# A change to a kernel

A Trainium2 kernel in raw Bass. Each change is traced through the code before it is run; then its result is given, and at the end why.

## The inputs

From the reference program:

~~~python
D_MODEL = 1024
BATCH = 1
SEQ = 256
DEPTH = 2
GRID_W = 64
WIN_H_MAX = 8
WIN_W = 16
COL_BLOCK = 16
COL_SLAB = 32
NA_HEADS = 8
NA_HEAD_DIM = 64
NA_WIDTH = NA_HEADS * NA_HEAD_DIM
GLA_HEADS = 4
GLA_DK = 64
GLA_DV = 128
GLA_QK_WIDTH = GLA_HEADS * GLA_DK
GLA_V_WIDTH = GLA_HEADS * GLA_DV
GLA_GATE_RANK = 16
GLA_TAU = 16.0
GLA_CHUNK = 64
MIX_WIDTH = NA_WIDTH + GLA_V_WIDTH
IN_SPLITS = (NA_WIDTH, NA_WIDTH, NA_WIDTH,
             GLA_QK_WIDTH, GLA_QK_WIDTH,
             GLA_V_WIDTH, GLA_V_WIDTH,
             GLA_GATE_RANK, GLA_GATE_RANK)
IN_WIDTH = sum(IN_SPLITS)
D_FF = 2816
EPS = 1e-6
NEG_INF = -1e30
D_MIX = D_MODEL
HEAD_DIM = 64
FOX_WIDTH = D_MIX // 4
DIL_WIDTH = D_MIX // 4
HGRN_WIDTH = D_MIX // 2
FOX_HEADS = FOX_WIDTH // HEAD_DIM
DIL_HEADS = DIL_WIDTH // HEAD_DIM
HGRN_EXPAND = 128
HGRN_HEADS = HGRN_WIDTH // HGRN_EXPAND
HGRN_VDIM = HGRN_WIDTH // HGRN_HEADS
HGRN_FDIM = HGRN_HEADS * HGRN_EXPAND
HGRN_CHUNK = 64
Q_BLOCK = 128
def setup_inputs(seed=0):
    out = dict(first_inputs(seed))
    for name, value in second_inputs(seed + 1).items():
        if name != "x":
            out[name + "_2"] = value
    return out
def setup_inputs(seed=0):
    import zlib
    import numpy as np
    out = dict(_drawn_inputs(seed))
    spreads = {}
    factors = {'ffn1_norm': 3.252,
     'na_gain': 2.78,
     'b_gate_f': 3.546,
     'b_gate_b': 3.711,
     'gla_gain': 5.325,
     'ffn2_norm': 5.462,
     'ffn1_norm_2': 4.959,
     'mix_norm_2': 3.894,
     'hgrn_lower_bounds_2': 33.114,
     'hgrn_out_norm_2': 27.297,
     'ffn2_norm_2': 5.774,
     'final_norm_2': 8.327}
    for name, (base, spread) in spreads.items():
        noise = np.random.default_rng([zlib.crc32(name.encode()), seed]).standard_normal(out[name].shape)
        drawn = base * np.exp(spread * noise) if base else spread * noise
        out[name] = jnp.asarray(drawn.astype(out[name].dtype))
    for name, factor in factors.items():
        out[name] = (out[name] * factor).astype(out[name].dtype)
    return out
~~~

## The kernel

This version passes the check below. Parts that the changes do not touch are left out, as marked.

~~~python
import numpy as np
import concourse.bass as bass
from concourse import mybir
from contextlib import ExitStack
F32 = mybir.dt.float32
F32R = mybir.dt.float32r
BF16 = mybir.dt.bfloat16
I32 = mybir.dt.int32
U8 = mybir.dt.uint8
ALU = mybir.AluOpType
ACT = mybir.ActivationFunctionType
AX = mybir.AxisListType
P = 128
T = 256
D = 1024
KC = D // P
FF = 2816
GROUPS = FF // 256
LAYERS = 2
# ... lines 20 to 26 left out
MIX = [MIX1, MIX2]
# ... lines 28 to 30 left out
SPAN_AFTER = [{i + 3: i for i in range(9)}, {i + 4: i for i in range(9)}]
ITEM_AFTER = [{4: 0, 5: 1, 6: 2, 7: 3, 8: 4, 9: 5, 10: 6, 11: 7}, {6: 0, 7: 1, 8: 2, 10: 3, 11: 4, 12: 5, 13: 6}]
# ... lines 33 to 36 left out
SPLIT_ORDER = [list(range(14)) + [15, 14], list(range(18))]
SLOT_USES = [[2 * FFN_USES[s] + m.count(s) for s in range(3)] for m in MIX_SLOTS]
PCOLS = {"ffn1": (0, 8), "mix": (8, 8), "ffn2": (16, 8), "ogain": (24, 4), "rgain": (28, 4), "bias": (32, 4)}
PN = 36
# ... lines 41 to 48 left out
OUT_PAIRS = [2, 3, 0, 1]
def build(nc, stream0, stream1, stream2, xt, params, final_gain, code_w, gate_w, forget_w, rpb,
          lower, positions, forget_bias, c_square, c_level, c_col, c_att, c_freq, c_sel, c_reset, out):
    ctx = ExitStack()
    with ctx:
# ... lines 54 to 63 left out
        h_hi = sb("h_hi", [P, KC, T], F32R)
        h_lo = sb("h_lo", [P, KC, T], F32R)
        scratch = sb("scratch", [P, 2, 512])
# ... lines 67 to 69 left out
        square = sb("square", [P, 2, P])
        ident, ones = square[:, 0, :], square[:, 1, :]
# ... lines 72 to 76 left out
        par_all = sb("par_all", [P, 2 * LAYERS, PN])
        par = sb("par", [P, PN])
        fgain = sb("fgain", [P, 2, KC])
        freq = sb("freq", [P, 1])
        eps = sb("eps", [P, 1])
        lb = sb("lb", [P, LAYERS, 4])
# ... lines 83 to 108 left out
        dec = part(6144, 4, T)
# ... lines 110 to 113 left out
        qk2, qks2 = part(10240, 2, 4, T), part(12288, 2, 4, T)
# ... lines 115 to 121 left out
        bank = [ctx.enter_context(nc.psum_tensor(f"bank{i}", [P, 512], F32)) for i in range(8)]
        PB, PD, PX = bank[0:2], bank[2:6], bank[6:8]
        first_loaded, level_ready = sem("first_loaded"), sem("level_ready")
# ... lines 125 to 133 left out
        rs_ready, h_ready, hhi_ready, hlo_ready = sem("rs_ready"), sem("h_ready"), sem("hhi_ready"), sem("hlo_ready")
# ... lines 135 to 142 left out
        nsq, nms, nrs = sem("nsq"), sem("nms"), sem("nrs")
# ... lines 144 to 152 left out
        def mix_use(b, L, i):
            s = MIX_SLOTS[b][i]
            return s, use(b, L, s, FFN_USES[s] + MIX_SLOTS[b][:i].count(s))
        def ffn_use(b, L, j, kind, g):
            first, last = isinstance(g, int) and g == 0, isinstance(g, int) and g == GROUPS - 1
            if kind == "gate":
                s, off = (1, 0) if first else (0, g - 1)
            elif kind == "up":
                s, off = (2, 0) if first else (1, g)
            else:
                s, off = (0, GROUPS - 1) if last else (2, g + 1)
# ... lines 164 to 178 left out
        def _(sp):
            def load(s, n):
# ... lines 181 to 185 left out
                sp.dma_start(raw[s][:, bass.ds(place, 1), :], streams[s][bass.ds(unit, 1), :, :].rearrange("a p n -> p a n"))\
# ... lines 187 to 198 left out
            for b in range(2):
                with sp.Fori(0, LAYERS) as L:
                    ffn(b, L, 0)
                    for i in range(len(MIX[b]) + UNITS_OUT):
                        load(*mix_use(b, L, i))
                    ffn(b, L, 1)
            sp.wait_ge(x_ready, 4 * 14 + 4)
            sp.dma_start(out, x[:, :, :]).then_inc(stored, 16)
            sp.wait_ge(stored, 16)
        @block.gpsimd
# ... lines 209 to 233 stand in the diff
                pool.wait_ge(heads_done, L + 1)
                pool.dma_start(cw[:, :, :], code_w[bass.ds(L, 1), :, :, :].rearrange("a p k c -> p (a k) c"))\
                    .then_inc(small_loaded, 16)
                pool.dma_start(gw[0:32, :], gate_w[bass.ds(L, 1), :, :].rearrange("a p c -> p (a c)"))\
                    .then_inc(small_loaded, 16)
                for qr in range(2):
                    for hd in range(8):
                        row = rpb[bass.ds((L * 8 + hd) * 465 + (5 - qr) * 31 - 48, 1)]
                        src = bass.AP(tensor=row.tensor, offset=row.offset, ap=[[1, 64], [31, 6], [1, 64]])
                        pool.dma_start(bias_t[64 * qr:64 * qr + 64, hd, :, :], src).then_inc(bias_loaded, 16)
# ... lines 244 to 249 left out
            with pool.Fori(0, LAYERS) as L:
                pool.wait_ge(heads_done, L + LAYERS + 1)
                pool.dma_start(fw[:, :, :], forget_w[bass.ds(L, 1), :, :, :].rearrange("a p k c -> p (a k) c"))\
                    .then_inc(small_loaded, 16)
                pool.dma_start(fbias[:, :], forget_bias[bass.ds(L, 1), :, :].rearrange("a p c -> p (a c)"))\
                    .then_inc(small_loaded, 16)
        @block.tensor
        def _(pe):
            mm = nc.tensor.matmul
            def ready(s, n):
                pe.wait_ge(lo_done[s], n + RAW + 1)
            def column_unit(dst, s, token_major, first_norm=None):
                hi, lo = w_hi[s], w_lo[s]
                for c in range(2):
                    for k in range(KC):
                        if first_norm is not None and c == 0 and k % 2 == 0:
                            pe.wait_ge(hlo_ready, 4 * first_norm + k // 2 + 1)
                        o = dst[:, c * T:(c + 1) * T]
                        if token_major:
                            tok = slice(c * P, (c + 1) * P)
                            w = slice(k * 256, (k + 1) * 256)
                            trio = [(h_hi[:, k, tok], hi[:, w]), (h_hi[:, k, tok], lo[:, w]), (h_lo[:, k, tok], hi[:, w])]
                        else:
                            w = slice(k * 256 + c * P, k * 256 + (c + 1) * P)
                            trio = [(hi[:, w], h_hi[:, k, :]), (hi[:, w], h_lo[:, k, :]), (lo[:, w], h_hi[:, k, :])]
                        for j, (a, r) in enumerate(trio):
                            last = mm(o, a, r, start=(k == 0 and j == 0), stop=(k == KC - 1 and j == 2))
                return last
            def row_unit(s, chunks_hi, chunks_lo, final=False):
                for k in range(2):
                    for c in range(KC):
                        w = slice(k * D + c * P, k * D + (c + 1) * P)
                        o = PD[c // 2][:, (c % 2) * T:(c % 2 + 1) * T]
                        for j, (a, r) in enumerate(((w_hi[s], chunks_hi[:, k, :]), (w_hi[s], chunks_lo[:, k, :]), (w_lo[s], chunks_hi[:, k, :]))):
                            last = mm(o, a[:, w], r, start=False, stop=final and k == 1 and j == 2 and c % 2 == 1)
                return last
            def clear_accumulators():
                for d in PD:
                    mm(d[:, :], zero[:, :], square[:, :, :].rearrange("p a b -> p (a b)").bitcast(BF16), start=True, stop=False)
            def mean_square(nn, bank=PX[0]):
                for k in range(KC):
                    if k % 2 == 0:
                        pe.wait_ge(sq_ready, 4 * nn + k // 2 + 1)
                    last = mm(bank[:, 0:T], ones, h[:, k, :], start=(k == 0), stop=(k == KC - 1))
                last.then_inc(ms_ready, 1)
            def ffn(b, L, j):
# ... lines 296 to 309 left out
                gate(PX, 0, split_no(b, L, 2 * j))
                mean_square(nn, PD[0])
                up(PX, 0)
# ... lines 313 to 323 left out
            def span_step(b, L, t):
# ... lines 325 to 329 left out
                src = (qk1, qk2)[b] if kind == "diag" else (qks1, qks2)[b]
                for j in range(2):
                    if b == 1 and kind == 128 and j == 1:
                        continue
                    for hd in range(4):
                        if b == 0:
                            rows, ch = slice(64 * (hd % 2), 64 * (hd % 2) + 64), hd // 2
                        else:
                            rows, ch = slice(0, P), hd
                        tt = 1 - j if kind == 128 else j
                        o, at = (hd % 2, 2 * j + hd // 2) if b == 0 else (j, hd)
                        last = mm(PD[o][:, at * P:(at + 1) * P], src[rows, 1, ch, j * P:(j + 1) * P],
                                  src[rows, 0, ch, tt * P:(tt + 1) * P], start=True, stop=True)
                last.then_inc(span_ready, 1)
            def recurrence_out(b, L):
                pe.wait_ge(span_copied, len(STEPS) * (layer_no(b, L) + 1))
                for hd in range(4):
# ... lines 347 to 349 left out
                    if b == 0:
                        mm(o[:, at:at + T], v0, decay_A[:, 0, hd, :], start=True, stop=False)
                        last = mm(o[:, at:at + T], v1, decay_A[:, 1, hd, :], start=False, stop=True)
                    else:
                        mm(o[:, at:at + P], v0, decay_A[:, 0, hd, 0:P], start=True, stop=True)
                        mm(o[:, at + P:at + T], v0, decay_A[:, 0, hd, P:T], start=True, stop=False)
                        last = mm(o[:, at + P:at + T], v1, decay_A[:, 1, hd, P:T], start=False, stop=True)
                last.then_inc(o_ready, 1)
            def recurrence_norm(b, L):
                pe.wait_ge(max_ready, 8 * layer_no(b, L) + 8)
                pe.wait_ge(o_sq, layer_no(b, L) + 1)
                for i in range(2):
                    last = mm(PX[i][:, :], ones, dec[:, 2 * i:2 * i + 2, :], start=True, stop=True)
                last.then_inc(o_ms, 1)
            def scores(b, L, i):
# ... lines 365 to 372 left out
                q = slice(tile * P, (tile + 1) * P)
                for e in range(2):
                    rows = slice(64 * e, 64 * e + 64)
                    fox = b == 1 and hp < 2
                    o = PX[e]
                    last = mm(o[:, 0:T], aq[rows, hp, q], ak[rows, hp, :], start=True, stop=not fox)
                    if fox:
                        hd = 2 * hp + e
                        mm(o[:, 0:T], sel[:, hd:hd + 1].to_broadcast((4, P)), fc[:, 1, :], start=False, stop=False)
                        last = mm(o[:, 0:T], fc[:, 0, q], sel[:, hd:hd + 1].to_broadcast((4, T)), start=False, stop=True)
                last.then_inc(score_ready, 1)
            def transposes(b, L, i):
                no = 8 * layer_no(b, L) + i
                pe.wait_ge(p_ready, no + 1)
                if i >= 1:
                    pe.wait_ge(pt_copied, no)
                for n in range(4):
                    last = nc.tensor.transpose(PD[2][:, n * P:(n + 1) * P], scratch[:, i % 2, n * P:(n + 1) * P], ident)
                last.then_inc(pt_ready, 1)
            def heads(b, L, i):
# ... lines 393 to 397 left out
                for e in range(2):
                    for kt in range(2):
                        last = mm(PD[3][64 * e:64 * e + 64, 0:P], av[:, kt, hp * P + 64 * e:hp * P + 64 * e + 64],
                                  pT[:, i % 2, (2 * e + kt) * P:(2 * e + kt + 1) * P], start=(kt == 0), stop=(kt == 1))
                last.then_inc(head_ready, 1)
            def mixing(b, L):
# ... lines 404 to 410 left out
                for k in range(KC):
                    last = mm(PX[1][0:width, 0:T], w[:, k, :], h[:, k, :], start=(k == 0), stop=(k == KC - 1))
                last.then_inc(code_ready, 1)
                for i, name in enumerate(MIX[b]):
                    s, n = mix_use(b, L, i)
                    ready(s, n)
                    if i >= 2:
                        pe.wait_ge(evicted, unit_no(b, L, i) - 1)
                    column_unit(PB[i % 2], s, name in TOKEN_MAJOR, split_no(b, L, 1) if i == 0 else None).then_inc(used[s], 1)
                    if b == 0 and i == 0:
                        pe.wait_ge(code_copied, L + 1)
                        for c in range(4):
# ... lines 423 to 435 stand in the diff
                            heads(b, L, item - 1)
                    elif b == 1 and i == ROTATE_AFTER:
                        transposes(b, L, 2)
                        pe.wait_ge(max_ready, 8 * layer_no(b, L) + 3)
                        pe.wait_ge(evicted, unit_no(b, L, i) + 1)
                        for n in range(2):
                            mm(PX[n][:, :], rot_m[:, :], (aq, ak)[n][:, 2:4, :], start=True, stop=True).then_inc(rot_ready, 1)
                        heads(b, L, 2)
                pe.wait_ge(evicted, unit_no(b, L, len(MIX[b])))
                recurrence_out(b, L)
                if b == 1:
                    transposes(b, L, 6)
                    scores(b, L, 7)
                    heads(b, L, 6)
# ... lines 450 to 461 stand in the diff
                    s, n = mix_use(b, L, len(MIX[b]) + i)
                    ready(s, n)
                    row_unit(s, h_hi[:, 2 * pair:2 * pair + 2, :], h_lo[:, 2 * pair:2 * pair + 2, :], final=i == 3).then_inc(used[s], 1)
            for s in range(3):
                pe.sem_inc(used[s], 1)
            pe.wait_ge(const_set, 2)
            pe.wait_ge(first_loaded, 16 * N_FIRST)
            for b in range(2):
# ... lines 470 to 475 left out
        def _(act):
            fn = nc.scalar.activation
            def split(s, n):
                act.wait_ge(raw_ready[s], 16 * n + 32)
                act.wait_ge(used[s], n + 1)
                fn(w_hi[s][:, :], raw[s][:, bass.ds(n % RAW, 1), :].rearrange("p a n -> p (a n)"), ACT.Copy).then_inc(hi_done[s], 1)
            def norm(nn, mixing_no=None):
# ... lines 483 to 486 left out
                rsqrt(rs[:, :], PX[0][:, 0:T], 1.0 / D).then_inc(rs_ready, 1)
                if mixing_no is not None:
                    for k in range(4):
                        act.wait_ge(h_ready, 4 * mixing_no + k + 1)
                        fn(h_hi[:, 2 * k:2 * k + 2, :], h[:, 2 * k:2 * k + 2, :], ACT.Copy).then_inc(hhi_ready, 1)
            def rsqrt(dst, src, scale):
                fn(dst, src, ACT.Ln, bias=eps[:, :], scale=scale)
                act.drain()
                return fn(dst, dst, ACT.Exp, scale=-0.5)
            def ffn(b, L, j):
                nn = norm_no(b, L, 2 * j)
                if j == 0:
                    split(*ffn_use(b, L, j, "gate", 0))
                    act.wait_ge(layer_par, layer_no(b, L) + 1)
                for k in range(4):
                    act.wait_ge(x_ready, 4 * nn + k + 1)
                    for c in range(2 * k, 2 * k + 2):
                        ins = fn(h_hi[:, c, :], x[:, c, :], ACT.Copy, scale=gain(("ffn1", "ffn2")[j], c))
                    ins.then_inc(hhi_ready, 1)
                for k in range(4):
                    fn(h[:, 2 * k:2 * k + 2, :], x[:, 2 * k:2 * k + 2, :], ACT.Square).then_inc(sq_ready, 1)
                if j == 0:
                    split(*ffn_use(b, L, j, "up", 0))
                split(*ffn_use(b, L, j, "gate", 1))
                split(*ffn_use(b, L, j, "up", 1))
                act.wait_ge(ms_ready, nn + 1)
                rsqrt(rs[:, :], PD[0][:, 0:T], 1.0 / D).then_inc(rs_ready, 1)
                def gate_exp(g):
                    act.wait_ge(gate_ready, ffn_no(b, L, j, g) + 1)
                    act.wait_ge(a_ready, ffn_no(b, L, j, g) + 1)
                    fn(gate_e, scratch[:, 0, :], ACT.Exp, scale=-1.0).then_inc(eg_ready, 1)
                def gated_hi(g):
# ... lines 519 to 522 left out
                    fn(act_hi[:, :, :].rearrange("p a b -> p (a b)"), scratch[:, 1, :], ACT.Copy).then_inc(ahi_ready, 1)
                gate_exp(0)
                gated_hi(0)
                split(*ffn_use(b, L, j, "down", 0))
                with act.Fori(2, GROUPS) as g:
                    gate_exp(g - 1)
                    split(*ffn_use(b, L, j, "gate", g))
                    split(*ffn_use(b, L, j, "up", g))
                    gated_hi(g - 1)
                    split(*ffn_use(b, L, j, "down", g - 1))
                gate_exp(GROUPS - 1)
                split(*ffn_use(b, L, j, "down", GROUPS - 1))
                gated_hi(GROUPS - 1)
            def evict(b, L, i):
                name = MIX[b][i]
                slot, n = mix_use(b, L, i)
                act.wait_ge(used[slot], n + 2)
                src = PB[i % 2][:, :]
                kind, half = name[:2], int(name[2]) if len(name) > 2 else 0
                two = src.rearrange("p (c t) -> p c t", c=2)
                pair, cols = slice(2 * half, 2 * half + 2), slice(256 * half, 256 * half + 256)
                scale = 0.125 if kind in ("nq", "gq", "fq", "dq") else 1.0
                if kind == "nq":
                    for c in range(2):
                        dst = aq[:, 2 * half + c, :]
                        rev = bass.AP(tensor=dst.tensor, offset=dst.offset + 63, ap=[dst.ap[0], [64, 4], [-1, 64]])
                        ins = fn(rev, src[:, c * T:(c + 1) * T].rearrange("p (r c) -> p r c", c=64), ACT.Copy, scale=scale)
                    ins.then_inc(evicted, 1)
                    return
                if kind in ("gr", "hq"):
                    fn(sig_tmp[b][:, pair, :], two, ACT.Exp, scale=-1.0)
                if kind == "hg":
                    fn(rg[:, pair, :], two, ACT.Exp, scale=-1.0).then_inc(evicted, 1)
                    return
                dst = {"nk": ak[:, pair, :], "gr": rg[:, pair, :], "nv": av[:, :, cols], "gv": rv[:, :, cols],
# ... lines 558 to 560 left out
                       "hq": qk2[:, 0, pair, :], "hf": qk2[:, 1, pair, :]}[kind]
                fn(dst, two, ACT.Copy, scale=scale).then_inc(evicted, 1)
# ... lines 563 to 574 left out
            def span_exp(b, L, t):
                act.wait_ge(d_ready, (len(STEPS) - 1) * layer_no(b, L) + t)
                fn(dec[:, :, :], dec[:, :, :], ACT.Exp, scale=(1 / 16, 1.0)[b]).then_inc(e_ready, 1)
            def recurrence_squares(b, L):
                act.wait_ge(o_ready, layer_no(b, L) + 1)
                for i in range(2):
                    ins = fn(dec[:, 2 * i:2 * i + 2, :].rearrange("p a b -> p (a b)"), PD[i][:, :], ACT.Square)
                ins.then_inc(o_sq, 1)
            def recurrence_rs(b, L):
                act.wait_ge(o_ms, layer_no(b, L) + 1)
                for i in range(2):
                    fn(cum[:, 2 * i:2 * i + 2, :].rearrange("p a b -> p (a b)"), PX[i][:, :], ACT.Ln, bias=eps[:, :], scale=1.0 / P)
                act.drain()
                fn(cum[:, :, :], cum[:, :, :], ACT.Exp, scale=-0.5).then_inc(o_rs, 1)
            def mixing(b, L):
                lno = layer_no(b, L)
                nn = norm_no(b, L, 1)
                nunits = len(MIX[b])
                for i in range(2):
                    split(*mix_use(b, L, i))
                norm(nn, lno)
                split(*mix_use(b, L, 2))
                act.wait_ge(code_ready, lno + 1)
                if b == 0:
                    fn(codes[0:32, :], PX[1][0:32, 0:T], ACT.Copy).then_inc(code_copied, 1)
                else:
                    softplus(scratch[0:4, 0, 0:T], fc[:, 0, :], LAYERS + 2 * L)
                def softmax(i):
                    no = 8 * lno + i
                    act.wait_ge(max_ready, no + 1)
                    for e in range(2):
                        fn(scratch[:, i % 2, e * T:(e + 1) * T], scratch[:, i % 2, e * T:(e + 1) * T], ACT.Exp,
                           bias=stat[:, i % 2, e:e + 1], accum_out=stat[:, i % 2, 2 + e:3 + e])
                    act.drain().then_inc(exp_ready, 1)
                def copy_pt(i):
                    no = 8 * lno + i
                    act.wait_ge(pt_ready, no + 1)
                    if i >= 2:
                        act.wait_ge(head_ready, no - 1)
                    fn(pT[:, i % 2, :], PD[2][:, :], ACT.Copy).then_inc(pt_copied, 1)
                def copy_head(i):
                    hp, tile = i // 2, i % 2
                    no = 8 * lno + i
                    act.wait_ge(head_ready, no + 1)
                    dst = h[:, hp, tile * P:(tile + 1) * P]
                    if b == 0:
                        rev = bass.AP(tensor=dst.tensor, offset=dst.offset + 63, ap=[dst.ap[0], [64, 2], [-1, 64]])
                        fn(rev, PD[3][:, 0:P].rearrange("p (r c) -> p r c", c=64), ACT.Copy).then_inc(head_copied, 1)
                    else:
                        fn(dst, PD[3][:, 0:P], ACT.Copy).then_inc(head_copied, 1)
                def split_mixed(k):
                    act.wait_ge(mix_ready, 4 * lno + k + 1)
# ... lines 627 to 638 stand in the diff
                        act.drain()
# ... lines 640 to 649 stand in the diff
                        copy_pt(2)
                        copy_head(2)
                    if i + 1 in SPAN_AFTER[b] and SPAN_AFTER[b][i + 1] == 0:
                        span_exp(b, L, 1)
# ... lines 654 to 659 stand in the diff
                    sigmoid(rg[:, :, :]).then_inc(sig_ready, 1)
                recurrence_squares(b, L)
                if b == 1:
                    copy_pt(6)
                    copy_head(6)
                    softmax(7)
                recurrence_rs(b, L)
                copy_pt(7)
                copy_head(7)
                for k in range(2):
                    split_mixed(k)
# ... lines 671 to 683 stand in the diff
            act.add_instruction(mybir.InstLoadActFuncSet(name=nc.get_next_instruction_name(), act_func_set_id=EXP_LN_SET, ins=[], outs=[]))
            act.wait_ge(lb_step, 1)
            fn(lbt[:, 0:2, :], lbt[:, 0:2, :], ACT.Exp).then_inc(lb_step, 1)
            act.wait_ge(lb_step, 3)
            fn(lb_all[:, :, 0, :], lb_all[:, :, 0, :], ACT.Ln, scale=2.0 ** 40)
            fn(lb_all[:, :, 1, :], lb_all[:, :, 2, :], ACT.Ln).then_inc(lb_step, 1)
            act.wait_ge(const_set, 2)
            for b in range(2):
                with act.Fori(0, LAYERS) as L:
# ... lines 693 to 696 left out
        @block.vector
        def _(dve):
            v = nc.vector
            tt, ts, stt = v.tensor_tensor, v.tensor_scalar, v.scalar_tensor_tensor
            def wide(ap, *shape):
                return ap.to_broadcast(shape)
            def split(s, n):
                dve.wait_ge(hi_done[s], n + 1)
                tt(w_lo[s][:, :], raw[s][:, bass.ds(n % RAW, 1), :].rearrange("p a n -> p (a n)"), w_hi[s][:, :].bitcast(F32),
# ... lines 706 to 719 stand in the diff
                    two = x[:, 2 * k:2 * k + 2, :].rearrange("p a b -> p (a b)")
                    stt(two, PD[k][:, :], scale, two, ALU.mult, ALU.add).then_inc(x_ready, 1)
            def ffn(b, L, j):
                nn = norm_no(b, L, 2 * j)
                if j == 0:
                    split(*ffn_use(b, L, j, "gate", 0))
                for k in range(4):
                    dve.wait_ge(hhi_ready, 4 * split_no(b, L, 2 * j) + k + 1)
                    for c in range(2 * k, 2 * k + 2):
                        ins = stt(h_lo[:, c, :], x[:, c, :], gain(("ffn1", "ffn2")[j], c), h_hi[:, c, :].bitcast(F32),
                                  ALU.mult, ALU.subtract)
                    ins.then_inc(hlo_ready, 1)
                if j == 0:
                    split(*ffn_use(b, L, j, "up", 0))
                def two(ap):
                    return ap.rearrange("p (c t) -> p c t", c=2)
                rs2 = wide(rs[:, None, :], P, 2, T)
                def scaled_gate(banks, g):
                    s, n = ffn_use(b, L, j, "gate", g)
                    dve.wait_ge(used[s], n + 2)
                    tt(two(scratch[:, 0, :]), two(banks[0][:, :]), rs2, ALU.mult).then_inc(gate_ready, 1)
                def gated(banks, g):
                    dve.wait_ge(eg_ready, ffn_no(b, L, j, g) + 1)
                    ts(gate_e, gate_e, 1.0, None, ALU.add)
                    tt(two(scratch[:, 0, :]), two(scratch[:, 0, :]), rs2, ALU.mult)
# ... lines 745 to 747 left out
                    tt(gate_e, gate_e, scratch[:, 0, :], ALU.mult)
# ... lines 749 to 751 left out
                    tt(scratch[:, 1, :], gate_e, banks[1][:, :], ALU.mult).then_inc(a_ready, 1)
                def gated_lo(g):
                    dve.wait_ge(ahi_ready, ffn_no(b, L, j, g) + 1)
                    tt(act_lo[:, :, :].rearrange("p a b -> p (a b)"), scratch[:, 1, :],
                       act_hi[:, :, :].rearrange("p a b -> p (a b)").bitcast(F32), ALU.subtract).then_inc(alo_ready, 1)
                split(*ffn_use(b, L, j, "gate", 1))
                split(*ffn_use(b, L, j, "up", 1))
                dve.wait_ge(rs_ready, nn + 1)
                scaled_gate(PX, 0)
                gated(PX, 0)
                gated_lo(0)
                split(*ffn_use(b, L, j, "down", 0))
                with dve.Fori(2, GROUPS) as g:
                    scaled_gate(PB, g - 1)
                    gated(PB, g - 1)
                    split(*ffn_use(b, L, j, "gate", g))
                    split(*ffn_use(b, L, j, "up", g))
                    gated_lo(g - 1)
                    split(*ffn_use(b, L, j, "down", g - 1))
# ... lines 771 to 773 left out
                split(*ffn_use(b, L, j, "down", GROUPS - 1))
                if j == 0:
                    for i in range(2):
                        split(*mix_use(b, L, i))
                update(*ffn_use(b, L, j, "down", GROUPS - 1), 0.5)
            def halves(ap, m):
                w = ap.rearrange("p c (n two m) -> p (c n) two m", two=2, m=m)
                return w[:, :, 0, :], w[:, :, 1, :]
            def less(dst, a, r):
                shape = tuple(dst.shape)
                a = a if tuple(a.shape) == shape else wide(a, *shape)
                r = r if tuple(r.shape) == shape else wide(r, *shape)
                return tt(dst, a, r, ALU.subtract)
            def chunk(ap, c):
                return ap[:, :, 64 * c:64 * c + 64]
            def span_decay(b, L, t):
                m = STEPS[t]
                fq, fk = (dec[:, 0:2, :], dec[:, 2:4, :]) if b == 0 else (dec[:, :, :], dec[:, :, :])
# ... lines 792 to 810 left out
                else:
                    def add(dst, a, r):
                        return tt(dst, a, wide(r, *dst.shape), ALU.add)
# ... lines 814 to 823 left out
            def span_scale(b, L, t):
# ... lines 825 to 829 left out
                if b == 0:
                    tt(qks1.rearrange("p a b t -> p (a b t)"), qk1.rearrange("p a b t -> p (a b t)"),
                       dec[:, :, :].rearrange("p a t -> p (a t)"), ALU.mult).then_inc(qks_ready, 1)
                else:
                    m = STEPS[t]
                    tt(halves(qks2[:, 0, :, :], m)[1], halves(qk2[:, 0, :, :], m)[1], halves(dec[:, :, :], m)[1], ALU.mult)
                    tt(halves(qks2[:, 1, :, :], m)[0], halves(qk2[:, 1, :, :], m)[0], halves(dec[:, :, :], m)[0], ALU.mult)\
                        .then_inc(qks_ready, 1)
            def span_copy(b, L, t):
# ... lines 839 to 842 left out
                for n in range(2):
                    if b == 1 and kind == 128 and n == 1:
                        continue
                    if b == 0:
                        swap = kind == 128
                        base = decay_A[:, 0, n, P if swap else 0:T]
                        dst = bass.AP(tensor=base.tensor, offset=base.offset,
                                      ap=[base.ap[0], [4 * T - P if swap else 4 * T + P, 2], [2 * T, 2], [1, P]])
                        src = PD[n][:, :].rearrange("p (j h t) -> p j h t", j=2, h=2)
                        spread = lambda m: wide(m[:, None, None, :], P, 2, 2, P)
                    else:
                        tile = 1 - n if kind == 128 else n
                        dst = decay_A[:, n, :, tile * P:(tile + 1) * P]
                        src = PD[n][:, :].rearrange("p (h t) -> p h t", h=4)
                        spread = lambda m: wide(m[:, None, :], P, 4, P)
                    if kind == "diag":
                        ins = tt(dst, src, spread(ident), ALU.mult)
                    elif kind == 128:
                        ins = v.tensor_copy(dst, src)
                    else:
                        ins = v.copy_predicated(dst, spread(level[:, b, MASKED.index(kind), :]), src)
                ins.then_inc(span_copied, 1)
                dve.drain()
            def scans(rows, src, dst):
                for c in range(4):
                    v.tensor_tensor_scan(dst[:, c, :], reset[:, :], src[:, c, :], 0.0, ALU.mult, ALU.add)
                dve.drain()
                v.tensor_copy(tot[:, :, 0:4], dst.rearrange("p c (n t) -> p c n t", t=64)[:, :, :, 63])
                dve.drain()
                tt(tot[:, :, 4:5], tot[:, :, 0:1], tot[:, :, 1:2], ALU.add)
            def gates(b, L):
                tmp = qks1.rearrange("p a b t -> p (a b) t")
                dve.wait_ge(z_ready, L + 1)
                for c in range(4):
                    ts(dec[:, c, :], PD[c // 2][:, (c % 2) * T:(c % 2 + 1) * T], gain("bias", c), None, ALU.add)
                dve.drain().then_inc(logit_ready, 1)
                dve.wait_ge(softplus_ready, L + 1)
                stt(dec[:, :, :], dec[:, :, :], 0.0, tmp, ALU.min, ALU.subtract)
                dve.drain()
                scans(4, dec, cum)
                tt(cum[:, 2:4, :], cum[:, 2:4, :], dec[:, 2:4, :], ALU.subtract)
                dve.drain()
            def forget_sums(L):
                z, t = fc[:, 0, :], scratch[0:4, 0, 0:T]
                dve.wait_ge(code_ready, LAYERS + L + 1)
                dve.wait_ge(small_loaded, 32 * (LAYERS + L + 1))
                v.memset(fc[:, 1, :], 1.0)
                ts(z, PX[1][0:4, 0:T], fbias[:, :], None, ALU.add).then_inc(logit_ready, 1)
                dve.wait_ge(softplus_ready, LAYERS + 2 * L + 1)
                stt(z, z, 0.0, t, ALU.min, ALU.subtract)
                dve.drain()
                v.tensor_tensor_scan(t, fc[:, 1, :], z, 0.0, ALU.mult, ALU.add)
                dve.drain()
# ... lines 896 to 902 stand in the diff
                dve.wait_ge(softplus_ready, LAYERS + 2 * L + 2)
                stt(dec[:, :, :], z, 0.0, dec[:, :, :], ALU.min, ALU.subtract)
                dve.drain()
                tt(z, dec[:, :, :], z, ALU.subtract)
                tt(dec[:, :, :], dec[:, :, :], wide(lbs[:, 1, :, None], P, 4, T), ALU.add)
                dve.drain()
                tt(mx, dec[:, :, :], wide(lbs[:, 0, :, None], P, 4, T), ALU.max)
# ... lines 910 to 915 stand in the diff
                dve.drain()
                scans(4, mx, cum)
                dve.drain()
            def recurrence_out(b, L):
                lno = layer_no(b, L)
                dve.wait_ge(sig_ready, L + 1 if b == 0 else 2 * L + 4)
                if b == 0:
                    tt(rg[:, :, :], rg[:, :, :], sig_tmp[0], ALU.mult)
                    dve.drain()
# ... lines 925 to 931 left out
                for k in range(2):
                    tt(h[:, 4 + 2 * k:6 + 2 * k, :], h[:, 4 + 2 * k:6 + 2 * k, :], rg[:, 2 * k:2 * k + 2, :], ALU.mult)\
                        .then_inc(mix_ready, 1)
            def mixed_lo(lno, k):
                dve.wait_ge(mixhi_ready, 4 * lno + k + 1)
                two = slice(2 * OUT_PAIRS[k], 2 * OUT_PAIRS[k] + 2)
                tt(h_lo[:, two, :], h[:, two, :], h_hi[:, two, :].bitcast(F32), ALU.subtract).then_inc(mixlo_ready, 1)
            def mixing(b, L):
                lno = layer_no(b, L)
                nunits = len(MIX[b])
                dve.wait_ge(level_ready, 1)
                norm(norm_no(b, L, 1), split_no(b, L, 1), "mix")
                split(*mix_use(b, L, 2))
                def rotate(L):
                    for i in range(2):
                        dve.wait_ge(rot_ready, 2 * L + i + 1)
                        y, t = (aq, ak)[i][:, 2:4, :], scratch[:, 1, :].rearrange("p (c t) -> p c t", c=2)
                        tt(t, PX[i][:, :].rearrange("p (c t) -> p c t", c=2), wide(cos_sin[:, 1:2, :], P, 2, T), ALU.mult)
                        tt(y, y, wide(cos_sin[:, 0:1, :], P, 2, T), ALU.mult)
                        dve.drain()
                        tt(y, y, t, ALU.add).then_inc(rot_done, 1)
                        dve.drain()
                def masked(i):
# ... lines 955 to 957 left out
                    sc = scratch[:, i % 2, :].rearrange("p (e k) -> p e k", e=2)
                    if i >= 2:
                        dve.wait_ge(pt_ready, no - 1)
                    for e in range(2):
# ... lines 962 to 965 left out
                        tt(sc[:, e, :], PX[e][:, 0:T], extra, ALU.add)
# ... lines 967 to 970 left out
                def normalise(i):
                    no = 8 * lno + i
                    dve.wait_ge(exp_ready, no + 1)
                    v.reciprocal(stat[:, i % 2, 2:4], stat[:, i % 2, 2:4])
                    dve.drain()
                    for e in range(2):
                        sc = scratch[:, i % 2, e * T:(e + 1) * T]
                        ins = ts(sc, sc, stat[:, i % 2, 2 + e:3 + e], None, ALU.mult)
                    ins.then_inc(p_ready, 1)
# ... lines 980 to 989 stand in the diff
                        tt(qk2[:, 0, :, :], qk2[:, 0, :, :], sig_tmp[1], ALU.mult)
                        dve.drain()
                    t = SPAN_AFTER[b].get(i, 99)
                    if i + 1 in SPAN_AFTER[b] and SPAN_AFTER[b][i + 1] == 0:
                        dve.wait_ge(evicted, unit_no(b, L, (1, 3)[b]) + 1)
                        span_scale(b, L, 0)
                        span_decay(b, L, 1)
                    if t < len(STEPS):
                        span_copy(b, L, t)
                    item = ITEM_AFTER[b].get(i)
                    if item is not None:
                        if item == 0:
                            if b == 0:
                                dve.wait_ge(bias_masked, L + 1)
                            else:
                                dve.wait_ge(mask2_loaded, 16)
                        masked(item)
                    elif b == 1 and i == ROTATE_AFTER:
                        rotate(L)
                    if t + 1 < len(STEPS):
                        span_scale(b, L, t + 1)
# ... lines 1011 to 1016 stand in the diff
                    masked(7)
                    normalise(7)
                recurrence_out(b, L)
# ... lines 1020 to 1025 stand in the diff
                            ins = stt(h[:, c, :], h[:, c, :], gain("ogain", c), rs[:, :], ALU.mult, ALU.mult)
                        ins.then_inc(mix_ready, 1)
                else:
                    dve.wait_ge(head_copied, 8 * lno + 8)
                    dve.sem_inc(mix_ready, 2)
# ... lines 1031 to 1037 stand in the diff
            for s in range(3):
                dve.sem_inc(lo_done[s], RAW)
                dve.sem_inc(raw_ready[s], 16)
            dve.sem_inc(a_ready, 1)
            dve.sem_inc(heads_done, 1)
            dve.wait_ge(first_loaded, 16 * N_FIRST)
            posf, ang, turns = scratch[:, 0, T:2 * T], scratch[:, 1, 0:T], scratch[:, 1, T:2 * T]
            v.tensor_copy(posf, scratch[:, 0, 0:T].bitcast(I32))
            dve.drain()
            ts(ang, posf, freq[:, :], None, ALU.mult)
# ... lines 1048 to 1052 left out
            ts(turns, turns, ROUND, None, ALU.subtract)
# ... lines 1054 to 1066 left out
            tt(lbt[:, 2, :], lb[:, 0, :], lb[:, 1, :], ALU.max)
            dve.drain()
            tt(lbt[:, 0:2, :], lb[:, :, :], wide(lbt[:, 2:3, :], P, 2, 4), ALU.subtract).then_inc(lb_step, 1)
            dve.wait_ge(lb_step, 2)
            tt(lbt[:, 2, :], lbt[:, 0, :], lbt[:, 1, :], ALU.add)
# ... lines 1072 to 1074 left out
            tt(lbt[:, 0:2, :], lbt[:, 0:2, :], wide(lbt[:, 3:4, :], P, 2, 4), ALU.mult)
            dve.drain()
            tt(lbt[:, 2, :], lbt[:, 0, :], lbt[:, 1, :], ALU.add)
            dve.drain()
            tt(lb[:, 0, :], lbt[:, 0, :], lbt[:, 0, :], ALU.subtract)
            tt(lb[:, 1, :], lbt[:, 2, :], lbt[:, 0, :], ALU.subtract)
            dve.drain()
            ts(lb[:, :, :], lb[:, :, :], 0.0, 1.0 - 1e-6, ALU.max, ALU.min)
            dve.drain()
            ts(lb_all[:, :, 2, :], lb[:, :, :], -1.0, 1.0, ALU.mult, ALU.add)
            ts(lb_all[:, :, 0, :], lb[:, :, :], 1e-30, None, ALU.max).then_inc(lb_step, 1)
            dve.wait_ge(lb_step, 4)
            ts(lb_all[:, :, 0, :], lb_all[:, :, 0, :], float(40 * np.log(2.0)), None, ALU.subtract)
# ... lines 1088 to 1090 left out
            for b in range(2):
                with dve.Fori(0, LAYERS) as L:
                    v.tensor_copy(par[:, :], par_all[:, bass.ds(layer_no(b, L), 1), :].rearrange("p a n -> p (a n)"))
                    if b == 1:
                        v.tensor_copy(lbs[:, :, :].rearrange("p a b -> p (a b)"),
                                      lb_all[:, bass.ds(L, 1), :, :].rearrange("p a b c -> p (a b c)"))
# ... lines 1097 to 1107 left out
N_FIRST, N_CONSTS = 5, 6
# ... lines 1109 to 1111 left out
def constants():
# ... lines 1113 to 1122 left out
    c["c_square"] = sq
# ... lines 1124 to 1148 left out
    c["c_freq"] = np.where(j < 16, f[j % 8], 0.0).astype(np.float32)[:, None]
# ... lines 1150 to 1161 left out
        for L in range(LAYERS):
# ... lines 1163 to 1180 left out
def kernel(**inputs):
# ... lines 1182 to 1192 left out
        for L in range(LAYERS):
# ... lines 1194 to 1200 left out
    arrays["params"] = np.ascontiguousarray(np.stack(pars, 1))
# ... lines 1202 to 1209 left out
    arrays["lower"] = np.ascontiguousarray(np.stack([per_part(i["hgrn_lower_bounds_2"][L]) for L in range(LAYERS)], 1))
    arrays["positions"] = np.ascontiguousarray(i["positions_2"].reshape(1, T))
# ... lines 1212 to 1219 left out
~~~

## The check

Each version is built for the chip and then run in the instruction-level simulator with its race detector on. The run must end, and the outputs must be finite and agree with the reference within bounds. A version can fail by a data race, a semaphore race, a deadlock, NaN or inf, wrong values, a read of memory that it has not written, or a refusal by the build. The simulator fills memory that was never written with NaN and refuses most reads of bytes that still belong to an earlier tile. The race detector takes semaphore waits and drains, with what follows from them, as order. Queue order serves between TensorE's matmuls and transposes, except in the row-tile case below; on another engine it does not order a compute instruction's write after an earlier compute instruction's read, whatever the distance. It also counts as data races, when nothing orders them, two engines on one PSUM bank and 32-partition quadrant, reads included; two matmuls from different row tiles of one tiling mode into one bank and quadrant; and two Pool instructions in which different Q7 cores both read or both write the same 16 partitions, the cores being counted from each operand's start partition. A wait on an engine's compute instruction covers its earlier compute instructions. Most reads of SBUF or PSUM bytes last written under another tensor's name are refused, padding included.

## Change 1, to the kernel above

~~~diff
--- before.py
+++ after.py
@@ -209,25 +209,17 @@
         def _(pool):
             pool.memset(zero[:, :], 0.0).then_inc(const_set, 1)
             pool.memset(eps[:, :], EPS).then_inc(const_set, 1)
-            n = [0, 0]
-            def first(dst, src):
-                pool.dma_start(dst, src).then_inc(first_loaded, 16)
-                n[0] += 1
+            n = [0]
             def const(dst, src):
                 pool.dma_start(dst, src).then_inc(consts_loaded, 16)
-                n[1] += 1
-            first(scratch[:, 0, 0:T].bitcast(I32), bass.AP(tensor=positions.tensor, offset=0, ap=[[0, P], [1, T]]))
-            first(freq[:, :], c_freq)
-            first(lb[:, :, :], lower)
-            first(par_all[:, :, :], params)
-            first(square[:, :, :], c_square[:, 0:2, :])
+                n[0] += 1
             const(rot_m[:, :], c_square[:, 2, :])
             const(level_int.bitcast(I32), c_level.rearrange("p a b c -> p (a b c)"))
             const(reset[:, :], c_reset)
             const(fgain[:, :, :], final_gain)
             const(col_mask[:, :], c_col)
             const(sel[:, :], c_sel)
-            assert n == [N_FIRST, N_CONSTS]
+            assert n[0] == N_CONSTS
             pool.wait_ge(consts_loaded, 16 * N_CONSTS)
             pool.tensor_copy(level[:, :, :, :].rearrange("p a b c -> p (a b c)"), level_int.bitcast(I32)).then_inc(level_ready, 1)
             with pool.Fori(0, LAYERS) as L:
@@ -423,13 +415,13 @@
                             last = mm(PD[c // 2][:, (c % 2) * T:(c % 2 + 1) * T], gw[0:32, c * P:(c + 1) * P], codes[0:32, :],
                                       start=True, stop=True)
                         last.then_inc(z_ready, 1)
+                    item = ITEM_AFTER[b].get(i)
+                    before = item is not None and item >= 1 and not (b == 1 and item == 3)
+                    if before:
+                        transposes(b, L, item - 1)
                     if i in SPAN_AFTER[b]:
                         span_step(b, L, SPAN_AFTER[b][i])
-                    item = ITEM_AFTER[b].get(i)
                     if item is not None:
-                        before = item >= 1 and not (b == 1 and item == 3)
-                        if before:
-                            transposes(b, L, item - 1)
                         pe.wait_ge(evicted, unit_no(b, L, i) + 1)
                         scores(b, L, item)
                         if before:
@@ -450,12 +442,12 @@
                 recurrence_norm(b, L)
                 transposes(b, L, 7)
                 heads(b, L, 7)
-                if b == 0:
-                    pe.wait_ge(nsq, L + 1)
-                    for c in range(4):
-                        last = mm(PX[0][:, 0:T], ones, dec[:, c, :], start=(c == 0), stop=(c == 3))
-                    last.then_inc(nms, 1)
                 for i, pair in enumerate(OUT_PAIRS):
+                    if b == 0 and i == 1:
+                        pe.wait_ge(nsq, L + 1)
+                        for c in range(4):
+                            last = mm(PX[0][:, 0:T], ones, dec[:, c, :], start=(c == 0), stop=(c == 3))
+                        last.then_inc(nms, 1)
                     pe.wait_ge(mixlo_ready, 4 * layer_no(b, L) + i + 1)
                     if i == 0:
                         clear_accumulators()
@@ -627,12 +619,18 @@
                     pair = OUT_PAIRS[k]
                     fn(h_hi[:, 2 * pair:2 * pair + 2, :], h[:, 2 * pair:2 * pair + 2, :], ACT.Copy).then_inc(mixhi_ready, 1)
                 for i in range(nunits):
+                    item = ITEM_AFTER[b].get(i)
+                    before = item is not None and item >= 1 and not (b == 1 and item == 3)
                     evict(b, L, i)
-                    split(*mix_use(b, L, SPLIT_ORDER[b][i + 3]))
+                    if before:
+                        copy_pt(item - 1)
+                    if i < nunits - 1:
+                        split(*mix_use(b, L, SPLIT_ORDER[b][i + 3]))
                     if b == 0 and i == 0:
                         softplus(qks1.rearrange("p a b t -> p (a b) t"), dec[:, :, :], L)
                     if b == 1 and i == 1:
                         softplus(dec[:, :, :], qk2[:, 1, :, :], LAYERS + 2 * L + 1)
+                    if b == 1 and i == 2:
                         act.wait_ge(gsilu, L + 1)
                         fn(qk2[:, 1, :, :], qk2[:, 1, :, :], ACT.Exp)
                         fn(qks2[:, 0, :, :], qks2[:, 0, :, :], ACT.Exp)
@@ -640,10 +638,8 @@
                         fn(qks2[:, 0, :, :], qks2[:, 0, :, :], ACT.Ln, bias=1.0).then_inc(rg_done, 1)
                     if b == 1 and i == 3:
                         sigmoid(sig_tmp[1]).then_inc(sig_ready, 1)
-                    item = ITEM_AFTER[b].get(i)
                     if item is not None:
-                        if item >= 1 and not (b == 1 and item == 3):
-                            copy_pt(item - 1)
+                        if before:
                             copy_head(item - 1)
                         softmax(item)
                     elif b == 1 and i == ROTATE_AFTER:
@@ -654,6 +650,8 @@
                     t = SPAN_AFTER[b].get(i, 99)
                     if t + 2 < len(STEPS):
                         span_exp(b, L, t + 2)
+                    if i == nunits - 1:
+                        split(*mix_use(b, L, SPLIT_ORDER[b][i + 3]))
                 if b == 0:
                     sigmoid(sig_tmp[0]).then_inc(sig_ready, 1)
                 else:
@@ -671,13 +669,20 @@
                 if b == 0:
                     act.drain()
                     fn(dec[:, :, :], h[:, 0:4, :], ACT.Square).then_inc(nsq, 1)
+                    split(*mix_use(b, L, SPLIT_ORDER[b][nunits + 3]))
                     act.wait_ge(nms, L + 1)
                     rsqrt(rs[:, :], PX[0][:, 0:T], 1.0 / 512).then_inc(nrs, 1)
                 for k in range(2, 4):
                     split_mixed(k)
-                split(*mix_use(b, L, SPLIT_ORDER[b][nunits + 3]))
+                if b == 1:
+                    split(*mix_use(b, L, SPLIT_ORDER[b][nunits + 3]))
                 split(*ffn_use(b, L, 1, "up", 0))
                 split(*ffn_use(b, L, 1, "gate", 0))
+            first = [(scratch[:, 0, 0:T].bitcast(I32), bass.AP(tensor=positions.tensor, offset=0, ap=[[0, P], [1, T]])),
+                     (freq[:, :], c_freq), (lb[:, :, :], lower), (par_all[:, :, :], params), (square[:, :, :], c_square[:, 0:2, :])]
+            assert len(first) == N_FIRST
+            for dst, src in first:
+                act.dma_start(dst, src).then_inc(first_loaded, 16)
             act.dma_start(x[:, :, :], xt).then_inc(x_loaded, 16)
             act.wait_ge(ang_ready, 1)
             fn(cos_sin[:, :, :], cos_sin[:, :, :], ACT.Sin).then_inc(trig_ready, 1)
@@ -706,14 +711,17 @@
                    ALU.subtract).then_inc(lo_done[s], 1)
             def norm(nn, sn, col):
                 dve.wait_ge(rs_ready, nn + 1)
+                def low(k):
+                    dve.wait_ge(hhi_ready, 4 * sn + k + 1)
+                    two = slice(2 * k, 2 * k + 2)
+                    tt(h_lo[:, two, :], h[:, two, :], h_hi[:, two, :].bitcast(F32), ALU.subtract).then_inc(hlo_ready, 1)
                 for k in range(KC):
                     ins = stt(h[:, k, :], x[:, k, :], gain(col, k), rs[:, :], ALU.mult, ALU.mult)
                     if k % 2:
                         ins.then_inc(h_ready, 1)
-                for k in range(4):
-                    dve.wait_ge(hhi_ready, 4 * sn + k + 1)
-                    two = slice(2 * k, 2 * k + 2)
-                    tt(h_lo[:, two, :], h[:, two, :], h_hi[:, two, :].bitcast(F32), ALU.subtract).then_inc(hlo_ready, 1)
+                        if k >= 3:
+                            low(k // 2 - 1)
+                low(3)
             def update(s, n, scale):
                 dve.wait_ge(used[s], n + 2)
                 for k in range(4):
@@ -896,7 +904,7 @@
                 ts(fc[:, 0, :], t, 1.0, None, ALU.mult)
                 ts(fc[:, 1, :], t, -1.0, None, ALU.mult)
                 dve.drain().then_inc(forget_ready, 1)
-            def hgrn_gates(L):
+            def hgrn_logits(L):
                 z, mx, mn = qk2[:, 1, :, :], qks2[:, 1, :, :], qks2[:, 0, :, :]
                 dve.wait_ge(evicted, unit_no(1, L, 1) + 1)
                 dve.sem_inc(logit_ready, 1)
@@ -910,6 +918,8 @@
                 tt(mn, dec[:, :, :], wide(lbs[:, 0, :, None], P, 4, T), ALU.min)
                 dve.drain()
                 tt(mn, mn, mx, ALU.subtract).then_inc(gsilu, 1)
+            def hgrn_gates(L):
+                z, mx, mn = qk2[:, 1, :, :], qks2[:, 1, :, :], qks2[:, 0, :, :]
                 dve.wait_ge(rg_done, L + 1)
                 tt(mx, mx, mn, ALU.add)
                 tt(z, z, wide(lbs[:, 2, :, None], P, 4, T), ALU.mult)
@@ -980,10 +990,13 @@
                 if b == 1:
                     forget_sums(L)
                 for i in range(nunits):
-                    split(*mix_use(b, L, SPLIT_ORDER[b][i + 3]))
+                    if i not in SPAN_AFTER[b]:
+                        split(*mix_use(b, L, SPLIT_ORDER[b][i + 3]))
                     if b == 0 and i == 0:
                         gates(b, L)
                     if b == 1 and i == 1:
+                        hgrn_logits(L)
+                    if b == 1 and i == 2:
                         hgrn_gates(L)
                     if b == 1 and i == 3:
                         dve.wait_ge(sig_ready, 2 * L + 3)
@@ -1011,6 +1024,8 @@
                     if t + 2 < len(STEPS):
                         dve.drain()
                         span_decay(b, L, t + 2)
+                    if i in SPAN_AFTER[b]:
+                        split(*mix_use(b, L, SPLIT_ORDER[b][i + 3]))
                     if item is not None:
                         normalise(item)
                 if b == 1:
@@ -1020,6 +1035,7 @@
                 mixed_lo(lno, 0)
                 mixed_lo(lno, 1)
                 if b == 0:
+                    split(*mix_use(b, L, SPLIT_ORDER[b][nunits + 3]))
                     dve.wait_ge(nrs, L + 1)
                     for k in range(2):
                         for c in range(2 * k, 2 * k + 2):
@@ -1031,7 +1047,8 @@
                 mixed_lo(lno, 2)
                 mixed_lo(lno, 3)
                 dve.drain().then_inc(heads_done, 1)
-                split(*mix_use(b, L, SPLIT_ORDER[b][nunits + 3]))
+                if b == 1:
+                    split(*mix_use(b, L, SPLIT_ORDER[b][nunits + 3]))
                 split(*ffn_use(b, L, 1, "up", 0))
                 split(*ffn_use(b, L, 1, "gate", 0))
                 update(*mix_use(b, L, nunits + 3), 1.0)
~~~

### Trace

1. The hunks, in order.
 - Pool: the five `first` DMAs (scratch, freq, lb, par_all, square) leave the Pool queue; `n` keeps one count.
 - PE: `transposes(item - 1)` (PD[2]) moves ahead of `span_step`.
 - PE: the b = 0 norm matmuls into PX[0] (nsq, nms) move from before the output loop to its i == 1.
 - ACT: `copy_pt` moves ahead of the split; the split of the last trip moves to the end of the body; the HGRN Exp/Ln chain moves from i == 1 to i == 2.
 - ACT: the b = 0 final mixing split moves between nsq and nms, and the five DMAs arrive here on `first_loaded`.
 - DVE: `norm` interleaves h_lo with h; `hgrn_gates` is cut in two (i == 1, i == 2).
 - DVE: the split goes late, after `span_decay`, when `i in SPAN_AFTER[b]`, else it stays at the top; the b = 0 final split moves before `nrs`.

2. Pool and ACT DMAs. ACT issues all five with `.then_inc(first_loaded, 16)`, reaching 80. DVE and PE wait for `16 * N_FIRST` = 80, the full count. The Trainium skill's "DMA: Bandwidth & Descriptors" says only the full increment means landed data; the waits ask exactly that. ACT is an HWDGE issuer and none of these accumulates; positions is bitcast to I32 at the destination. The ACT DMAs wait for nothing. Closed.

3. PE transposes before `span_step`. Could p_ready for item-1 need this trip's span? For b = 0, i = 5, item = 1: `transposes(0)` waits `p_ready` from `normalise(0)`, at the end of DVE trip 4. DVE trip 4 needs `span_ready` of t = 1, which PE issued in trip 4. PE trip 5 is not needed. PD[2] is written by the transpose, while the span matmuls write `PD[o]` with o in 0, 1. Closed.

4. b = 0 tail. PE: row_unit for output 0 needs mixlo 1; at i == 1 it waits nsq, writes PX[0], signals nms. ACT: nsq comes after `split_mixed(1)`, then split of unit 14, then nms. Could that split want `used` from a row unit behind nms? Row units 12 and 13 need mixlo 1 and 2, and DVE gives both before its own split and before nrs. PE thus passes nms and unit 13 without ACT going further. PX[0] was last read by `recurrence_rs` on ACT, earlier on that queue than the nsq increment which PE waits for. Closed.

5. DVE norm. Order becomes h 0..3, low(0), h 4, 5, low(1), h 6, 7, low(2), low(3). low(0) waits hhi 4*sn+1, which ACT gives after h_ready 1, signalled at k = 1. low(1) waits for the conversion of h 2, 3, signalled at k = 3. Each wait looks back only. hlo increments still climb 1 to 4. Closed.

6. HGRN halves. gsilu is given in DVE trip 1, awaited in ACT trip 2; rg_done is awaited in DVE trip 2. DVE's trip-2 split wants ACT's split in trip 2, issued before that chain. The order holds. ACT now evicts unit 2 (possibly into `sig_tmp[1]`) before the chain over qks2; the address of `sig_tmp[1]` is in left-out lines, so overlap stays undecided.

7. Last-trip split, b = 0. `SPLIT_ORDER[0]` has 16 entries and the last index used is nunits + 3, so nunits = 12 (three nq/nk/nv pairs, gq, gk, gv and gr pairs agree with the widths). Last trip i = 11. `SPAN_AFTER[0]` has keys 3..11, so 11 is in it and the DVE split is late. ACT trip 11: evict, copy_pt(6), copy_head(6), softmax(7), split(15). DVE trip 11: span_copy(8), masked(7), split(15), normalise(7). softmax(7) needs masked(7), which precedes the DVE split. No cycle here.

8. Last-trip split, b = 1. `SPLIT_ORDER[1]` has 18 entries, so nunits = 14; widths agree: three FoX units, three dilated units, eight HGRN units. Last trip i = 13. `SPAN_AFTER[1] = {i + 4: i for i in range(9)}` has keys 4..12. Is 13 among them? It is not. So DVE in trip 13 takes `if i not in SPAN_AFTER[b]: split(...)` at the top, for `SPLIT_ORDER[1][16]` = unit 16.

9. That DVE split begins with `dve.wait_ge(hi_done[s], n + 1)`. The increment comes from ACT's `fn(w_hi[s]...).then_inc(hi_done[s], 1)` for unit 16. On ACT, trip 13 skips the early place, since `i < nunits - 1` is 13 < 13, false. It runs evict(13), copy_pt(5), copy_head(5), then `softmax(6)`, because `ITEM_AFTER[1][13]` = 6. Only after that comes `if i == nunits - 1: split(...)`.

10. `softmax(6)` starts with `act.wait_ge(max_ready, no + 1)`, at L = 0: lno = 2, no = 8*2 + 6 = 22, so max_ready >= 23. Who brings it there? Each masked item raises it once, as `8 * layer_no + 8` in `recurrence_norm` confirms. Before trip 13 items 0..5 ran in trips 6, 7, 8, 10, 11, 12: 16 + 6 = 22. The 23rd is `masked(6)`, called in DVE trip 13, after the split at its top. DVE waits for ACT's hi_done; ACT waits for DVE's max_ready. No other engine increments either in the printed lines.

11. Can ACT's earlier work hand over hi_done by surplus? hi_done rises only in `split`, once per use, with n exact per slot, and DVE waits n + 1 of that use. Unit 16 is still unsplit, so it falls one short. Middle trip for contrast, i = 9: ACT splits unit 12 early, DVE late; no cycle. Trips 0..3: both early.

12. Weighing. The cycle in steps 8 to 10 holds on every schedule, in the first layer of block b = 1. The only earlier open point is the address of `sig_tmp[1]`, which no printed line makes a fault. The b = 0 block is expected to run through. Forecast: the run stops with ACT at `max_ready` and DVE at `hi_done`.

Verdict before the run: it deadlocks (chance of passing: 3 in 100).

### Result

The version deadlocked.

~~~text
DeadlockException: Deadlock detected!
simulate(): machine quiescent with 10 timeline(s) still parked — deadlock:
  Core 0: DVE waits for ACT, ACT waits for DVE.
  The program has branches, so an instruction said to be still to come may never run.
  Core 0: DVE is stuck at I-9098 (TensorTensor, kernel.py:710): hi_done2 (Sem112) is 70 and must be >= 71. ACT I-6935 (Activation, kernel.py:473) adds 1 on each pass of its loop, and ACT is stuck in that loop at I-7360; 11 more instructions would add to it.
  Core 0: ACT is stuck at I-7360 (Activation, kernel.py:598): max_ready (Sem151) is 22 and must be >= 23. DVE I-8901 (TensorScalarPtr, kernel.py:980) adds 1 on each pass of its loop, and DVE is stuck in that loop at I-9098; 7 more instructions would add to it.
  Core 0: PE is stuck at I-5236 (EventSemaphore, just before kernel.py:382): p_ready (Sem153) is 22 and must be >= 23. DVE I-8918 (TensorScalarPtr, kernel.py:988) adds 1 on each pass of its loop, and DVE is stuck in that loop at I-9098; 7 more instructions would add to it.
  Core 0: PL is stuck at I-9498 (FusedRegOps, just before kernel.py:244): heads_done (Sem172) is 3 and must be >= 4. DVE I-9155 (Drain, just before kernel.py:710) would add 1, but comes 40 instructions after I-9098, where DVE is stuck.
~~~

## Why change 1 failed

Another version passed the same check. Against the failing version:

~~~diff
--- before.py
+++ after.py
@@ -990,7 +990,8 @@
                 if b == 1:
                     forget_sums(L)
                 for i in range(nunits):
-                    if i not in SPAN_AFTER[b]:
+                    late = i in SPAN_AFTER[b] or i in ITEM_AFTER[b]
+                    if not late:
                         split(*mix_use(b, L, SPLIT_ORDER[b][i + 3]))
                     if b == 0 and i == 0:
                         gates(b, L)
@@ -1024,7 +1025,7 @@
                     if t + 2 < len(STEPS):
                         dve.drain()
                         span_decay(b, L, t + 2)
-                    if i in SPAN_AFTER[b]:
+                    if late:
                         split(*mix_use(b, L, SPLIT_ORDER[b][i + 3]))
                     if item is not None:
                         normalise(item)
~~~

In block b = 1 at L = 0, the last mixing trip is i = 13. `SPAN_AFTER[1]` has keys 4 to 12, so DVE takes `if i not in SPAN_AFTER[b]` and splits unit 16 at the top of the trip. It waits for `hi_done2` >= 71 and finds 70.

ACT would add that one, but change 1 put its last split behind `if i == nunits - 1:` at the end of the body, after `softmax(6)`. That softmax waits for `max_ready` >= 8*2 + 6 + 1 = 23. The count is 22, because `masked(6)` stands after DVE's split. Each engine waits for a later instruction of the other. PE at `p_ready` 22 and Pool at `heads_done` 3 are stuck behind them.

Before the change both splits came early in the trip, ahead of `softmax` and `masked`.

The repair's `late = i in SPAN_AFTER[b] or i in ITEM_AFTER[b]` differs from the old test only at b = 1, i = 13, since `ITEM_AFTER[1]` has 13. DVE then runs `masked(6)` first, splits under `if late:`, and normalises afterwards. The cycle is gone, so this is a cure.

The rule comes from the code and the message: two engines' wait orders must not cross. A chip would hang as well (not run): these are real semaphore waits, and the Trainium skill's "Debugging Trainium Hangs" lists unsatisfiable semaphore waits as a cause of hangs.

The trace in hindsight. The forecast was right, by the true cause. Steps 8 to 10 decided it: key 13 is missing from `SPAN_AFTER[1]`, ACT's split follows `softmax(6)`, and `max_ready` stands at 22 against 23, as the message prints. Step 11's "falls one short" matches 70 against 71. Step 6 left the address of `sig_tmp[1]` open because its lines are left out. The run went past that trip, and the repaired version, which keeps the same eviction order, passed, so the simulator found no fault there. Step 12's expectation that the b = 0 block runs through is confirmed by the stop at `heads_done` 3, one start value plus two finished layers.

To carry over. When a shared step is moved later on two engines under different conditions, list the trips each condition selects and check the first and last trip for a wait of each engine that now stands before what the other needs.
